# A change to a kernel

A Trainium2 kernel in raw Bass. Each change is traced through the code before it is run; then its result is given, and at the end why.

## The inputs

From the reference program:

~~~python
D_MODEL = 1024
BATCH = 1
SEQ = 128
DEPTH = 2
DEC_BATCH = 1
DEC_SEQ = 256
PAST_LEN = 128
GRID_W = 64
EPS = 1e-6
N_MOD = 6
POOL_GROUPS = 4
POOL_WINDOWS = (2, 4, 8, 16)
POOL_DIM = D_MODEL // 2
POOL_GROUP_DIM = POOL_DIM // POOL_GROUPS
ATT_HEADS = 4
ATT_QK_DIM = 64
ATT_V_DIM = 2 * ATT_QK_DIM
ATT_QK_TOTAL = ATT_HEADS * 2 * ATT_QK_DIM
ATT_DIM = ATT_HEADS * ATT_V_DIM
ROPE_BASE = 10000.0
Q_BLOCK = 128
SSD_DIM = D_MODEL // 2
SSD_HEAD_DIM = 64
SSD_HEADS = SSD_DIM // SSD_HEAD_DIM
SSD_GROUPS = 2
SSD_STATE = 128
SSD_CONV_W = 3
SSD_CHUNK = 128
SSD_XBC_DIM = SSD_DIM + 2 * SSD_GROUPS * SSD_STATE
MIX_DIM = POOL_DIM + ATT_DIM + SSD_DIM
IN_SIZES = (POOL_DIM, ATT_QK_TOTAL, ATT_QK_TOTAL, ATT_DIM, SSD_DIM, SSD_XBC_DIM, 2 * SSD_HEADS)
IN_DIM = sum(IN_SIZES)
FFN_DIM = ((8 * D_MODEL // 3 + 127) // 128) * 128
FFN_CONV_W = 3
kernel_name = 'hybrid_flow_prefix_trunk'
~~~

The reference program's inputs, by name, type and shape:

~~~text
x_prompt: float32 [1, 128, 1024]
x_sample: float32 [1, 256, 1024]
c: float32 [1, 1024]
cache_attn_k: float32 [1, 2, 128, 4, 2, 64]
cache_attn_v: float32 [1, 2, 128, 4, 128]
state_ssd: float32 [1, 2, 2, 8, 64, 128]
c_ctx: float32 [1024]
w_mod: float32 [2, 1024, 6144]
b_mod: float32 [2, 6144]
norm1_g: float32 [2, 1024]
w_in: float32 [2, 1024, 3600]
pool_w: float32 [2, 4, 128, 128]
pool_scale: float32 [2, 512]
att_lambda: float32 [2, 4, 64]
att_subln_g: float32 [2, 128]
ssd_conv_w: float32 [2, 3, 1024]
ssd_conv_b: float32 [2, 1024]
ssd_dt_bias: float32 [2, 2, 8]
ssd_A_log: float32 [2, 2, 8]
ssd_D: float32 [2, 8]
ssd_norm_g: float32 [2, 512]
w_gate: float32 [2, 1024, 3072]
b_gate: float32 [2, 3072]
w_branch: float32 [2, 1536, 1024]
w_out: float32 [2, 1024, 1024]
norm2_g: float32 [2, 1024]
ffn_w_up: float32 [2, 1024, 5632]
ffn_conv_w: float32 [2, 3, 5632]
ffn_conv_b: float32 [2, 5632]
ffn_w_down: float32 [2, 2816, 1024]
final_norm_g: float32 [1024]
~~~

## The kernel

This version passes the check below. Parts that the changes do not touch are left out, as marked.

~~~python
from contextlib import ExitStack
import numpy as np
import concourse.bass as bass
from concourse import mybir
F32 = mybir.dt.float32
F32R = mybir.dt.float32r
ALU = mybir.AluOpType
ACT = mybir.ActivationFunctionType
AX = mybir.AxisListType
P = 128
D = 1024
KT = D // P
DEPTH = 2
SEQ, LAT, PAST = 128, 256, 128
# ... lines 15 to 17 left out
T = CTX0 + SEQ
SEGS = ((0, LAT), (CTX0, T))
(A0, A1), (B0, B1) = SEGS
CHUNK0 = (0, P, CTX0)
NCH = 3
HEADS = 4
# ... lines 24 to 30 left out
FFN = ((8 * D // 3 + 127) // 128) * 128
FT = FFN // P
NEG = -1e30
TINY = 1e-37
XBC, UU, QQ, KK, VV, ZZ, GATE, BRANCH, OUT, UP, DOWN = (
    "xbc", "u", "q", "k", "v", "z", "gate", "branch", "out", "up", "down")
GROUPS = ([(XBC, j) for j in range(8)] + [(UU, j) for j in range(4)] + [(QQ, j) for j in range(4)]
# ... lines 38 to 40 left out
NG = len(GROUPS)
G_OF = {g: i for i, g in enumerate(GROUPS)}
BANKS = 4
LN_EXP = "natural_log_exp_and_others"
TANH_EXP = "exp_and_others"
DOWN_CUTS = ((0, 8), (8, 15), (15, FT))
UNITS = ([(XBC, j, 0) for j in range(8)] + [(UU, j, 0) for j in range(4)] + [(QQ, j, 0) for j in range(4)]
# ... lines 48 to 51 left out
NU = len(UNITS)
U_OF = {u: i for i, u in enumerate(UNITS)}
AHEAD = 3
NRAW, NMOD, NHL = 4, 2, 3
JOINT = 3
LEFT = (KT - 2) * P
POOLED_SQ = KT - 2
MODT = 6 * KT
# ... lines 60 to 86 left out
def updates(u):
    kind, _j, part = UNITS[u]
    return kind == OUT or kind == DOWN and part == 2
def closing_unit(g):
    kind, j = GROUPS[g]
# ... lines 92 to 94 left out
def done_after(u):
    kind, j, part = UNITS[u]
# ... lines 97 to 153 left out
NATT = HEADS * NCH
# ... lines 155 to 166 left out
Y_PAIRS = (KT - 2) // 2
Y_POOL = KT - 2
# ... lines 169 to 173 left out
def norm_number(l, nth):
    return 2 * l + nth - 1
def count(l, per, i):
    return l * per + i + 1
class Steps:
    def __init__(self, eng, sem):
        self.eng, self.sem, self.n = eng, sem, 0
    def then(self, ins):
        ins.then_inc(self.sem, 1)
        self.n += 1
        self.eng.wait_ge(self.sem, self.n)
def tables():
# ... lines 186 to 220 left out
    part, way, head = i // 16 % 2, i // 8 % 2, i % 8
# ... lines 222 to 225 left out
def build(nc, wstream, whead, par, bias, tab, xs, xp, cvec, cvec_rows, kc, vc, st0, fng, y, newk, newv, news):
    ctx = ExitStack()
    with ctx:
        def sb(name, shape, dt=F32, where=ctx):
            return where.enter_context(nc.sbuf_tensor(name, shape, dt))
        def sem(name):
            return ctx.enter_context(nc.semaphore(name))
        raw = sb("raw", [P, NRAW, P * KT])
        rawm = sb("rawm", [P, NMOD, P * KT])
        wh = sb("wh", [P, NHL, P * KT], F32R)
        wl = sb("wl", [P, NHL, P * KT], F32R)
# ... lines 237 to 249 left out
        with ExitStack() as a:
            ah = sb("ah", [P, FT, T], F32R, where=a)
            al = sb("al", [P, FT, T], F32R, where=a)
# ... lines 253 to 276 left out
        with ExitStack() as a:
# ... lines 278 to 282 left out
            part = sb("part", [P, 4 * P], where=a)
        with ExitStack() as a:
            yt = sb("yt", [P, KT, T], where=a)
# ... lines 286 to 295 left out
        th = sb("th", [P, 2, T])
        with ExitStack() as a:
            bd = sb("bd", [P, 4, P], F32R, where=a)
        sqa = sb("sqa", [P, T])
        rs = sb("rs", [P, T])
# ... lines 301 to 303 left out
        mod = sb("mod", [P, MODT, 2])
# ... lines 305 to 330 left out
        fg = sb("fg", [P, KT])
        bm = sb("bm", [P, NBIAS])
        selr = sb("selr", [P, 4], F32R)
        acc_all = ctx.enter_context(nc.psum_tensor("acc", [P, BANKS, 512], F32))
        acc = [acc_all[:, i, :] for i in range(BANKS)]
        rows_ps = acc_all[:, :, :].rearrange("p (v i) c -> p v (i c)", v=2)
        misc = ctx.enter_context(nc.psum_tensor("misc", [P, 512], F32))
        mix5 = ctx.enter_context(nc.psum_tensor("mix5", [P, 512], F32))
# ... lines 339 to 341 left out
        end_state = [b[:, :, :].rearrange("p a t -> p (a t)")[:, 0:4 * P] for b in (th, cv)]
        head_bank = [(mix7, mix5)[p % 2][:, 8 * (p // 2):8 * (p // 2) + 8] for p in range(KT // 2)]
        wt_bank = (acc[3], misc[:, :])
        mz = misc[:, 0:T]
        SUM_BANKS = (misc, mix5)
        ring = [cv[:, 0, :], cv[:, 1, :], th[:, 0, :], th[:, 1, :]]
# ... lines 348 to 354 left out
        ident, ones, le, ge, gt, lt = (tab_(n) for n in ("ident", "ones", "le", "ge", "gt", "lt"))
# ... lines 356 to 370 left out
        par_in = [sem(f"par_in{l}") for l in range(DEPTH)]
# ... lines 372 to 380 left out
        unit_used = sem("unit_used")
# ... lines 382 to 385 left out
        crow_ready = sem("crow_ready")
        cs_ready = sem("cs_ready")
        cs_tanh = sem("cs_tanh")
        cs_half = sem("cs_half")
        wt_done = sem("wt_done")
        wt_in = sem("wt_in")
        misc_done = sem("misc_done")
        att_ss = sem("att_ss")
        z_ss = sem("z_ss")
        zeroed = sem("zeroed")
# ... lines 396 to 401 stand in the diff
        rs_half = sem("rs_half")
        full_half = sem("full_half")
        h_full = sem("h_full")
        h_hi = sem("h_hi")
        h_lo = sem("h_lo")
        x_new = sem("x_new")
        cv_init = sem("cv_init")
        cv_done = sem("cv_done")
        cv_tanh = sem("cv_tanh")
        cv_out = sem("cv_out")
# ... lines 412 to 467 left out
        y_scaled = sem("y_scaled")
        y_ready = sem("y_ready")
        y_pooled = sem("y_pooled")
        y_out = sem("y_out")
# ... lines 472 to 477 left out
        NFULL = F_FF + FT
# ... lines 479 to 482 left out
        def wait_lo(eng, n):
            on_pool, number = lo_number(n)
            eng.wait_ge(pool_lo_done if on_pool else lo_done, number)
        def group_done(eng, l, g):
            eng.wait_ge(unit_used, count(l, NU, closing_unit(g)))
        def group_read(eng, l, g):
            kind, j = GROUPS[g]
            s_, per, i = {XBC: (cv_done, NCONV, j), UP: (cv_done, NCONV, 8 + j), UU: (u_in, 4, j), QQ: (qk_in, 8, j),
                          KK: (qk_in, 8, HEADS + j), VV: (v_in, NCH, j), ZZ: (z_done, 4, j), GATE: (g_done, 24, j),
                          BRANCH: (gb_done, 24, j), OUT: (x_new, 16, j), DOWN: (x_new, 16, KT + j)}[kind]
            eng.wait_ge(s_, count(l, per, i))
        def misc_read(eng, l, i):
            if i == 0 or i == M_N2:
                eng.wait_ge(rs_ready, count(l, 2, i == M_N2))
            elif i == M_DT:
                eng.wait_ge(dt_in, l + 1)
            elif i == M_DTT:
                eng.wait_ge(dt_raw, l + 1)
            elif i == M_SM:
                eng.wait_ge(sm_done, l + 1)
            elif i < M_ATT:
                eng.wait_ge(op_done, count(l, 4, i - M_PW))
            elif i < M_SSD:
# ... lines 506 to 510 left out
        def _(sp):
            sp.dma_start(cs[:, :], cvec).then_inc(cs_in, 16)
            sp.dma_start(bm[:, :], bias).then_inc(cs_in, 16)
            sp.dma_start(tb[:, 0:TAB_FIRST], tab[:, 0:TAB_FIRST]).then_inc(ones_in, 16)
            def load_head(j):
                sp.dma_start(head[:, 2 * j:2 * j + 2, :], whead[j].rearrange("p (a c) -> p a c", a=2)) \
                    .then_inc(head_in[j], 16)
            load_head(0)
            sp.dma_start(x[:, :, 0:LAT], xs).then_inc(x_in, 16)
            sp.dma_start(x[:, :, CTX0:T], xp).then_inc(x_in, 16)
            load_head(1)
            for i, (l, kind, u) in enumerate(STREAM):
                if i == JOINT:
                    for j in range(2, KT):
                        load_head(j)
                    sp.dma_start(prm[:, :], par[0]).then_inc(par_in[0], 16)
                if i == JOINT + 1:
                    sp.dma_start(tb[:, TAB_FIRST:NTAB], tab[:, TAB_FIRST:NTAB]).then_inc(tab_in, 16)
                if kind == "w":
                    if l or u >= NRAW:
                        wait_lo(sp, l * NU + u - NRAW)
                    sp.dma_start(raw[:, raw_slot(u), 0:COLS[u]], wstream[i, :, 0:COLS[u]]) \
                        .then_inc(raw_in[raw_slot(u)], 16)
                else:
                    n = MOD_NO[l, u]
# ... lines 536 to 549 stand in the diff
            nc.gpsimd.memset(cpad[:, :, :], 0.0).then_inc(zeroed, 1)
            def sum_square(j, n):
                if j >= POOLED_SQ:
                    return
                pool.wait_ge(sq_done, KT + (KT - 1) * n + j + 1)
                if j == 0:
                    nc.gpsimd.tensor_copy(sqa[:, :], th[:, 0, :]).then_inc(sq_sum, 1)
                else:
                    pool.wait_ge(sq_sum, POOLED_SQ * n + j)
                    nc.gpsimd.tensor_tensor(sqa[:, :], sqa[:, :], th[:, j % 2, :], ALU.add).then_inc(sq_sum, 1)
# ... lines 560 to 564 left out
            def lo(l, u):
                pool.wait_ge(hi_done, count(l, NU, u))
                s, n = (l * NU + u) % NHL, COLS[u]
                nc.gpsimd.tensor_tensor(wl[:, s, 0:n], raw[:, raw_slot(u), 0:n], wh[:, s, 0:n].bitcast(F32),
                                        ALU.subtract).then_inc(pool_lo_done, 1)
            def clear_pads(l):
                if l:
                    group_done(pool, l - 1, NG - 1)
# ... lines 573 to 577 left out
            def pooling(l, j):
# ... lines 579 to 582 left out
                step.then(nc.gpsimd.tensor_tensor(tmp[0][:, 1:UW], ut[:, j, 0:UW - 1], ut[:, j, 1:UW], ALU.add))
                lo, cur = 1, 0
                for i in range(j):
# ... lines 586 to 588 left out
                    step.then(nc.gpsimd.tensor_tensor(tmp[1 - cur][:, lo:hi], tmp[cur][:, lo - s:hi - s],
                                                      tmp[cur][:, lo + s:hi + s], ALU.add))
# ... lines 591 to 593 left out
                for (a, b), u0 in zip(SEGS, (ULAT, UCTX)):
                    n = b - a
                    step.then(nc.gpsimd.tensor_scalar(out[:, a:b], win[:, u0:u0 + n], 1.0 / WINDOWS[j], None, ALU.mult))
                    nc.gpsimd.tensor_tensor(out[:, a:a + PADL], win[:, u0:u0 + PADL], edge[:, j, 0, :], ALU.mult)
                    step.then(nc.gpsimd.tensor_tensor(out[:, b - PADL:b], win[:, u0 + n - PADL:u0 + n],
                                                      edge[:, j, 1, :], ALU.mult))
                    ins = nc.gpsimd.tensor_tensor(out[:, a:b], out[:, a:b], ut[:, j, u0:u0 + n], ALU.subtract)
                    if a == 0:
                        step.then(ins)
# ... lines 603 to 605 left out
            pool.dma_start(fg[:, :], fng).then_inc(fg_in, 16)
            for l in range(DEPTH):
# ... lines 608 to 612 left out
                for u in range(NU):
# ... lines 614 to 629 left out
                    if u == MIX0 + NATT + 2:
                        pool.wait_ge(av_done, count(l, NATT, NATT - 1))
# ... lines 632 to 639 left out
                    if BRANCH0 + 5 <= u < BRANCH0 + 9:
                        for j in (2 * (u - BRANCH0 - 5), 2 * (u - BRANCH0 - 5) + 1):
                            pool.wait_ge(gb_done, count(l, 24, KT + j))
                            nc.gpsimd.tensor_tensor(gates[:, j, :], gates[:, j, :], gates[:, KT + j, :], ALU.add) \
# ... lines 644 to 647 left out
                        pool.dma_start(crow_late[:, :, :], cvec_rows).then_inc(crow_in, 16)
                    if OUT0 <= u < UP0:
                        if u == OUT0:
                            pool.wait_ge(misc_done, count(l, NMISC, 0))
                        sum_square(u - OUT0, norm_number(l, 1))
                    if u == DOWN0 + 2 and l + 1 < DEPTH:
                        pool.wait_ge(h_full, count(l, NFULL, NFULL - 1))
                        load_params(l + 1)
                    if u >= DOWN0 and UNITS[u][2] == 2:
                        if u == DOWN0 + 2:
# ... lines 658 to 665 stand in the diff
        @block.tensor
        def _(pe):
            mm = nc.tensor.matmul
            def mean_squares(l, i):
                n = norm_number(l, i == M_N2)
                misc_turn(l, i)
                pe.wait_ge(sq_sum, POOLED_SQ * (n + 1))
                for (a0, a1), bank in zip(SEGS, SUM_BANKS):
                    mm(bank[:, a0:a1], ones, sqa[:, a0:a1], start=True, stop=False)
                pe.wait_ge(sq_done, KT + (KT - 1) * (n + 1))
                for (a0, a1), bank in zip(SEGS, SUM_BANKS):
                    mm(bank[:, a0:a1], ones, th[:, (KT - 2) % 2, a0:a1], start=False, stop=False)
                pe.wait_ge(sq_last, 2 * n + 1)
                mm(mz[:, A0:A1], ones, th[:, (KT - 1) % 2, A0:A1], start=False, stop=True).then_inc(sum_half, 1)
                pe.wait_ge(sq_last, 2 * n + 2)
                mm(mix5[:, B0:B1], ones, th[:, (KT - 1) % 2, B0:B1], start=False, stop=True).then_inc(misc_done, 1)
# ... lines 682 to 684 left out
            def conditioning_rows():
                for v in range(2):
                    for k in range(KT):
                        last = mm(acc[2 * v + k // 4][:, P * (k % 4):P * (k % 4) + P],
                                  cpad[:, k, v:v + 1].to_broadcast([P, P]), ident, start=True, stop=True)
                    last.then_inc(rows_made, 1)
            def head_transposes(j):
                n = PE_SCALE.index(j)
                pe.wait_ge(head_in[j], 16)
                if n == 0:
                    pe.wait_ge(crow_ready, 2)
                    pe.wait_ge(rs_ready, 1)
# ... lines 697 to 729 left out
            def first_joint():
                def weights(i, k):
                    return wh[:, i, P * k:P * k + P], wl[:, i, P * k:P * k + P]
                def high_products(k, i):
                    w1, w2 = weights(i, k)
# ... lines 735 to 775 left out
                low_product(k, 0).then_inc(unit_used, 1)
                for i in range(1, JOINT):
# ... lines 778 to 780 left out
                    low_product(k, i).then_inc(unit_used, 1)
            def first_squares():
                for j in range(KT):
                    pe.wait_ge(sq_done, j + 1)
                    last = mm(mz, ones, sq0[:, j, :], start=(j == 0), stop=(j == KT - 1))
                last.then_inc(misc_done, 1)
            def misc_turn(l, i):
                if i:
                    misc_read(pe, l, i - 1)
                elif l:
                    misc_read(pe, l - 1, NMISC - 1)
            def three(out, sh, sl, mhi, mlo, start, stop):
                mm(out, sh, mhi, start=start, stop=False)
                mm(out, sh, mlo, start=False, stop=False)
                return mm(out, sl, mhi, start=False, stop=stop)
            def unit(l, u):
                kind, j, part = UNITS[u]
                s = (l * NU + u) % NHL
                wait_lo(pe, l * NU + u)
                def blk(b):
                    return wh[:, s, P * b:P * b + P], wl[:, s, P * b:P * b + P]
                def open_bank(g):
                    if g >= BANKS:
                        group_read(pe, l, g - BANKS)
                    return acc[g % BANKS]
                if kind == VV:
                    for c in range(NCH):
                        g = G_OF[(VV, c)]
                        bank = acc[g % BANKS] if part else open_bank(g)
                        tok = slice(CHUNK0[c], CHUNK0[c] + P)
                        for kk in range(2):
                            k = 2 * part + kk
                            wsl = slice(4 * P * kk, 4 * P * kk + 4 * P)
                            last = three(bank[:, :], hh[:, k, tok], hl[:, k, tok], wh[:, s, wsl], wl[:, s, wsl],
                                         k == 0, k == KT - 1)
                elif kind == BRANCH:
                    b = j // KT
                    src = ((hh, hl, 0), (hh, hl, 4), (osh, osl, 0))[b]
                    for jj in range(2):
                        g = G_OF[(BRANCH, j + jj)]
                        bank = open_bank(g)
                        for k in range(4):
                            if jj == 0 and j % KT == 0:
                                pe.wait_ge(h_lo, count(l, NSPLIT, (SP_OP, SP_OT, SP_Z)[b] + k))
                            w1, w2 = blk(4 * jj + k)
                            last = three(bank[:, 0:T], w1, w2, src[0][:, src[2] + k, :], src[1][:, src[2] + k, :],
# ... lines 827 to 829 left out
                elif kind == DOWN:
                    g = G_OF[(DOWN, j)]
                    k0, k1 = DOWN_CUTS[part]
                    bank = open_bank(g) if part == 0 else acc[g % BANKS]
                    for k in range(k0, k1):
                        if j == 0:
                            pe.wait_ge(h_lo, count(l, NSPLIT, SP_FF + k))
                        w1, w2 = blk(k - k0)
                        last = three(bank[:, 0:T], w1, w2, ah[:, k, :], al[:, k, :], k == 0, k == FT - 1)
                else:
                    g = G_OF[(kind, j)]
                    bank = open_bank(g)
                    first = SP_MG if (kind, j) == (OUT, 0) else None
                    srch, srcl = (mh, ml) if kind == OUT else (hh, hl)
                    late = (KT - 2, KT - 1) if first is not None else ()
                    for k in range(KT - len(late)):
                        if first is not None:
                            pe.wait_ge(h_lo, count(l, NSPLIT, first + k))
                        w1, w2 = blk(k)
                        last = three(bank[:, 0:T], w1, w2, srch[:, k, :], srcl[:, k, :], k == 0, k == KT - 1)
                    for k in late:
                        pe.wait_ge(h_hi, count(l, NSPLIT, first + k))
                        w1, w2 = blk(k)
                        mm(bank[:, 0:T], w1, srch[:, k, :], start=False, stop=False)
                        mm(bank[:, 0:T], w2, srch[:, k, :], start=False, stop=False)
                    for k in late:
# ... lines 856 to 861 stand in the diff
                for i in range(JOINT):
                    wait_lo(pe, l * NU + u0 + i)
                    g = G_OF[(kind, i)]
                    if g >= BANKS:
                        group_read(pe, l, g - BANKS)
                    banks.append(acc[g % BANKS])
                def weights(i, k):
                    s = (l * NU + u0 + i) % NHL
                    return wh[:, s, P * k:P * k + P], wl[:, s, P * k:P * k + P]
                def product(i, k):
                    w1, w2 = weights(i, k)
                    return three(banks[i][:, 0:T], w1, w2, hh[:, k, :], hl[:, k, :], k == 0, k == KT - 1)
                for k in range(KT - 2):
                    pe.wait_ge(h_hi, count(l, NSPLIT, split0 + k))
                    for i in range(JOINT):
                        w1, w2 = weights(i, k)
                        mm(banks[i][:, 0:T], w1, hh[:, k, :], start=(k == 0), stop=False)
                        mm(banks[i][:, 0:T], w2, hh[:, k, :], start=False, stop=False)
# ... lines 880 to 887 left out
                w1, w2 = weights(0, KT - 1)
                mm(banks[0][:, 0:T], w1, hh[:, KT - 1, :], start=False, stop=False)
                mm(banks[0][:, 0:T], w2, hh[:, KT - 1, :], start=False, stop=False)
                pe.wait_ge(h_lo, count(l, NSPLIT, split0 + KT - 1))
                mm(banks[0][:, 0:T], w1, hl[:, KT - 1, :], start=False, stop=True).then_inc(unit_used, 1)
                for i in range(1, JOINT):
                    product(i, KT - 2)
                    product(i, KT - 1).then_inc(unit_used, 1)
            def time_steps(l):
                misc_turn(l, M_DT)
# ... lines 898 to 904 left out
                last.then_inc(misc_done, 1)
            def time_transposes(l):
                misc_turn(l, M_DTT)
# ... lines 908 to 910 left out
                last.then_inc(misc_done, 1)
            def cumulative(l):
                misc_turn(l, M_SM)
# ... lines 914 to 916 left out
                for i, (m_, d) in enumerate(((le, 0), (ge, 1), (gt, 0), (lt, 1))):
                    mm(mz[:, n * i:n * i + n], m_, a3[:, :, SSD_H * d:SSD_H * d + SSD_H], start=True, stop=True)
                mm(mz[:, 4 * n:6 * n], ones, adt[:, :], start=True, stop=True)
# ... lines 920 to 923 left out
                last.then_inc(misc_done, 1)
            def scores(l, i):
                h, t = divmod(i, NCH)
                nk, k0 = (PAST + LAT, 0) if t < 2 else (SEQ, PAST + CTX0)
# ... lines 928 to 931 left out
                if i:
                    pe.wait_ge(exp_done, count(l, NATT, i - 1))
# ... lines 934 to 938 left out
            def transposes(l, i):
                n = 3 if i % NCH < 2 else 1
                pe.wait_ge(a_done, count(l, NATT, i))
                if i:
                    pe.wait_ge(at_done, count(l, NATT, i - 1))
                elif l == 0:
                    pe.wait_ge(scale_ready, KT // 2)
                for b in range(n):
                    last = nc.tensor.transpose(mix7[:, P * b:P * b + P], pr[:, i % 2, 0, P * b:P * b + P], ident)
                last.then_inc(tr_done, 1)
            def values(l, i):
# ... lines 950 to 952 left out
                pe.wait_ge(at_done, count(l, NATT, i))
                pe.wait_ge(exp_done, count(l, NATT, min(i + 1, NATT - 1)))
                if i:
                    pe.wait_ge(o_done, count(l, NATT, i - 1))
# ... lines 957 to 961 left out
            def chunk(l, c):
                tok = slice(CHUNK0[c], CHUNK0[c] + P)
                pe.wait_ge(cv_out, count(l, 8 + FT, 7))
                if c:
                    pe.wait_ge(xt_in, count(l, NCH, c - 1))
                else:
                    pe.wait_ge(o_done, count(l, NATT, NATT - 1))
# ... lines 969 to 976 left out
            def chunk_state(l, k):
# ... lines 978 to 981 left out
                else:
                    pe.wait_ge(at_done, count(l, NATT, NATT - 1))
# ... lines 984 to 987 left out
            def rows(l, y_):
# ... lines 989 to 995 left out
                for d, bank in enumerate((mix5, mix6)):
                    w = 2 * g + d
                    last = mm(bank[:, :], selr[32 * c:32 * c + 32, w:w + 1].to_broadcast([32, P]),
                              bd[32 * c:32 * c + 32, :, :].rearrange("p i t -> p (i t)"), start=True, stop=True)
                last.then_inc(bc_done, 1)
            def scan_out(l, y_):
# ... lines 1002 to 1008 left out
                for i in range(4):
                    h = 4 * g + i
                    out = mix7[64 * (i % 2):64 * (i % 2) + 64, P * (i // 2):P * (i // 2) + P]
                    hs = slice(SSD_P * h, SSD_P * h + SSD_P)
                    ms = slice(P * i, P * i + P)
                    terms = [(xt[:, c, hs], ee[:, 0, ms])]
                    if c < 2:
                        terms += [(hst[:, (0, 3)[d] if c == 0 else (2, 1)[d], hs], eb[:, d, ms]) for d in range(2)]
                    for n, (s_, m_) in enumerate(terms):
                        last = mm(out, s_, m_, start=(n == 0), stop=(n == len(terms) - 1))
                last.then_inc(y_done, 1)
# ... lines 1020 to 1029 stand in the diff
                    time_transposes(l)
                if s == 3:
                    cumulative(l)
                if SLOT_PW <= s < SLOT_PW + 4:
                    j = s - SLOT_PW
                    misc_turn(l, M_PW + j)
                    pe.wait_ge(pooled, count(l, 4, j))
                    mm(mz, prm_("plw", P * j, P), gates[:, 16 + j, :], start=True, stop=True).then_inc(misc_done, 1)
                if SLOT_X <= s < SLOT_X + NCH:
                    if s == SLOT_X:
                        pe.wait_ge(exp_done, count(l, NATT, NATT - 1))
                    chunk(l, s - SLOT_X)
                if SLOT_A <= s < SLOT_A + HEADS:
                    h = s - SLOT_A
                    misc_turn(l, M_ATT + h)
                    pe.wait_ge(osq_done, l + 1)
                    mm(mz, ones, rst[:, h, :], start=True, stop=True).then_inc(misc_done, 1)
# ... lines 1047 to 1052 left out
                if SLOT_RMS <= s < SLOT_RMS + 2:
                    g = s - SLOT_RMS
                    misc_turn(l, M_SSD + g)
                    pe.wait_ge(zsq_done, 2 * l + g + 1)
                    mm(mz, ones, rst[:, 2 * g, :], start=True, stop=False)
                    mm(mz, ones, rst[:, 2 * g + 1, :], start=False, stop=True).then_inc(misc_done, 1)
# ... lines 1059 to 1064 left out
            head_sums(0)
            first_joint()
            for l in range(DEPTH):
                if l:
                    mean_squares(l, 0)
                    fill_gap()
                for u in range(NU):
                    if u in (0, UP0):
                        if u:
                            mean_squares(l, M_N2)
# ... lines 1075 to 1085 stand in the diff
            step = Steps(act, act_step)
            eps = tab_("eps")
            def hi(l, u):
                act.wait_ge(raw_in[raw_slot(u)], raw_value(l, u))
                if l * NU + u in BEHIND:
                    s = (l * NU + u) % NHL
                    act.wait_ge(joint_left, BEHIND.index(l * NU + u) + 1)
                    af(wh[:, s, 0:LEFT], raw[:, raw_slot(u), 0:LEFT], ACT.Copy).then_inc(hi_left, 1)
                    act.wait_ge(unit_used, l * NU + u - NHL + 1)
                    af(wh[:, s, LEFT:D], raw[:, raw_slot(u), LEFT:D], ACT.Copy).then_inc(hi_done, 1)
                    return
                if l * NU + u >= NHL:
                    act.wait_ge(unit_used, l * NU + u - NHL + 1)
                s, n = (l * NU + u) % NHL, COLS[u]
                af(wh[:, s, 0:n], raw[:, raw_slot(u), 0:n], ACT.Copy).then_inc(hi_done, 1)
            def inv_rms(l, i, n):
                if i == 0 and l == 0:
                    act.wait_ge(misc_done, count(l, NMISC, i))
                    step.then(af(rs[:, :], mz, ACT.Ln, bias=eps, scale=1.0 / n))
                    af(rs[:, :], rs[:, :], ACT.Exp, scale=-0.5).then_inc(rs_ready, 1)
# ... lines 1106 to 1110 left out
                act.wait_ge(sum_half, norm_number(l, i == M_N2) + 1)
                step.then(af(rs[:, A0:A1], mz[:, A0:A1], ACT.Ln, bias=eps, scale=1.0 / n))
                af(rs[:, A0:A1], rs[:, A0:A1], ACT.Exp, scale=-0.5).then_inc(rs_half, 1)
                act.wait_ge(misc_done, count(l, NMISC, i))
                step.then(af(rs[:, B0:B1], mix5[:, B0:B1], ACT.Ln, bias=eps, scale=1.0 / n))
                af(rs[:, B0:B1], rs[:, B0:B1], ACT.Exp, scale=-0.5).then_inc(rs_ready, 1)
# ... lines 1117 to 1120 left out
            def ahead(l, u):
                n = l * NU + u + AHEAD
                if n < DEPTH * NU:
                    hi(n // NU, n % NU)
            def affine(b, scale, shift0, j):
                for v, (a0, a1) in enumerate(SEGS):
                    last = af(b[:, a0:a1], b[:, a0:a1], ACT.Identity, bias=mod[:, shift0 + j, v:v + 1],
                              scale=scale[:, j, v:v + 1])
                step.then(last)
# ... lines 1130 to 1137 left out
            def head_part(p):
# ... lines 1139 to 1142 left out
                af(part[:, 0:n], mix6[:, 0:n], ACT.Copy).then_inc(part_in, 1)
# ... lines 1144 to 1178 left out
            def norm(l, nth):
                scale, shift0 = (sc2, 3 * KT) if nth else (sc1, 0)
                for j in range(KT):
                    b = ring[j % 4]
                    if j == 0:
                        act.wait_ge(full_half, norm_number(l, nth) + 1)
# ... lines 1185 to 1208 left out
            def square(n, j):
                act.wait_ge(x_new, KT * n + j + 1)
                if j >= 2:
                    act.wait_ge(sq_sum, POOLED_SQ * n + j - 1)
                af(th[:, j % 2, :], x[:, j, :], ACT.Square).then_inc(sq_done, 1)
            def evac(l, g):
                kind, j = GROUPS[g]
                bank = acc[g % BANKS]
                group_done(act, l, g)
                if kind in (XBC, UP):
# ... lines 1219 to 1226 left out
                    else:
                        act.wait_ge(cv_out, count(l, 8 + FT, j - 2 if kind == XBC else 8 + j // 2 - 1))
                    af(cv[:, b_, :], bank[:, 0:T], ACT.Identity, bias=prm_(b, tile), scale=prm_(w, 3 * tile + 1)) \
                        .then_inc(cv_init, 1)
                elif kind == UU:
                    act.wait_ge(pads, l + 1)
                    af(ut[:, j, ULAT:ULAT + LAT], bank[:, 0:LAT], ACT.Copy)
                    af(ut[:, j, UCTX:UCTX + SEQ], bank[:, CTX0:T], ACT.Copy).then_inc(u_in, 1)
                elif kind in (QQ, KK):
                    dst = qt[:, j, :] if kind == QQ else kt_[:, j, PAST:PAST + T]
                    af(dst, bank[:, 0:T], ACT.Copy).then_inc(qk_in, 1)
                elif kind == VV:
                    af(vv[:, 1 + j, :], bank[:, :], ACT.Copy).then_inc(v_in, 1)
                elif kind == ZZ:
                    if j < 2:
                        act.wait_ge(cv_out, count(l, 8 + FT, 7))
                    else:
                        act.wait_ge(z_done, count(l, 4, j - 2))
                    af(th[:, j % 2, :], bank[:, 0:T], ACT.Tanh, scale=0.5).then_inc(z_tanh, 1)
                elif kind == GATE:
# ... lines 1247 to 1250 left out
                    af(gates[:, j, :], bank[:, 0:T], ACT.Tanh, bias=bgh[:, j:j + 1], scale=0.5).then_inc(g_done, 1)
            def conv_silu(l, g):
                kind, j = GROUPS[g]
                n = j if kind == XBC else 8 + j
                if kind == XBC or kind == UP and j % 2 == 0:
# ... lines 1256 to 1259 left out
                    af(th[:, b_, :], cv[:, b_, :], ACT.Tanh).then_inc(cv_tanh, 1)
            def probabilities(l, i):
                nk = PAST + LAT if i % NCH < 2 else SEQ
                act.wait_ge(nm_done, count(l, NATT, i))
                if i >= 2:
                    act.wait_ge(tr_done, count(l, NATT, i - 2))
                    act.wait_ge(a_done, count(l, NATT, i - 2))
# ... lines 1267 to 1270 left out
            def mixers(l, s):
                if 1 <= s < NATT + 1:
                    i = s - 1
                    n = P * (3 if i % NCH < 2 else 1)
                    act.wait_ge(tr_done, count(l, NATT, i))
                    if i >= 2:
                        act.wait_ge(av_done, count(l, NATT, i - 2))
                    af(at_[:, i % 2, 0:n], mix7[:, 0:n], ACT.Copy).then_inc(at_done, 1)
                if 2 <= s < NATT + 2:
                    i = s - 2
                    h, t = divmod(i, NCH)
                    act.wait_ge(av_done, count(l, NATT, i))
                    if s < NATT:
                        act.wait_ge(nm_done, count(l, NATT, s))
# ... lines 1285 to 1287 left out
                if s == 0:
                    act.wait_ge(misc_done, count(l, NMISC, M_DT))
# ... lines 1290 to 1297 left out
                if s == SLOT_X:
                    act.wait_ge(o_done, count(l, NATT, NATT - 1))
                    act.wait_ge(a_done, count(l, NATT, NATT - 1))
                    act.wait_ge(av_done, count(l, NATT, NATT - 1))
# ... lines 1302 to 1309 left out
                if SLOT_A <= s < SLOT_A + HEADS:
# ... lines 1311 to 1315 left out
                    act.wait_ge(misc_done, count(l, NMISC, M_ATT + h))
# ... lines 1317 to 1343 left out
                if SLOT_RMS <= s < SLOT_RMS + 2:
                    g = s - SLOT_RMS
                    act.wait_ge(misc_done, count(l, NMISC, M_SSD + g))
# ... lines 1347 to 1358 left out
            for j in range(KT):
                af(sq0[:, j, :], x[:, j, :], ACT.Square).then_inc(sq_done, 1)
            act.preload_act_table_set(LN_EXP)
            act.wait_ge(ones_in, 16)
            for l in range(DEPTH):
# ... lines 1364 to 1373 left out
                for u in range(NU):
# ... lines 1375 to 1402 left out
                    for g in done:
# ... lines 1404 to 1408 left out
                        if kind in (OUT, DOWN):
                            if j < KT - 1:
                                square(2 * l + (kind == DOWN), j)
                            if kind == DOWN and l + 1 == DEPTH and j < KT - 1:
# ... lines 1413 to 1415 left out
                                af(yt[:, j, :], x[:, j, :], ACT.Copy, scale=fg[:, j:j + 1]).then_inc(y_scaled, 1)
# ... lines 1417 to 1437 left out
        def _(dve):
            ts, tt, stt = nc.vector.tensor_scalar, nc.vector.tensor_tensor, nc.vector.scalar_tensor_tensor
            step = Steps(dve, dve_step)
            def lo(l, u):
# ... lines 1442 to 1453 left out
                tt(wl[:, s, 0:n], raw[:, raw_slot(u), 0:n], wh[:, s, 0:n].bitcast(F32), ALU.subtract).then_inc(lo_done, 1)
            def low(l, i, dst, src, high_):
                dve.wait_ge(h_hi, count(l, NSPLIT, i))
                tt(dst, src, high_.bitcast(F32), ALU.subtract).then_inc(h_lo, 1)
# ... lines 1458 to 1461 left out
            def norm(l, nth):
                split0, shift0 = (SP_N2, 3 * KT) if nth else (SP_N1, 0)
                def full(j):
                    if j < 2:
                        dve.wait_ge(prescaled, 2 * norm_number(l, nth) + j + 1)
                        if j == 0:
                            dve.wait_ge(rs_half, norm_number(l, nth) + 1)
                            tt(ring[0][:, A0:A1], ring[0][:, A0:A1], rs[:, A0:A1], ALU.mult).then_inc(full_half, 1)
                            dve.wait_ge(rs_ready, 2 * l + nth + 1)
                            tt(ring[0][:, B0:B1], ring[0][:, B0:B1], rs[:, B0:B1], ALU.mult).then_inc(h_full, 1)
                            return
                        tt(ring[j], ring[j], rs[:, :], ALU.mult).then_inc(h_full, 1)
# ... lines 1474 to 1476 left out
                    tt(ring[j % 4], x[:, j, :], rs[:, :], ALU.mult).then_inc(h_full, 1)
# ... lines 1478 to 1493 left out
            def first_full(j):
                if j >= 4:
                    dve.wait_ge(h_lo, count(0, NSPLIT, SP_N1 + j - 4))
                tt(ring[j % 4], x[:, j, :], rs[:, :], ALU.mult).then_inc(h_full, 1)
# ... lines 1498 to 1547 left out
            def head_scale(p):
                j0, j1 = 2 * p, 2 * p + 2
                bank = head_bank[p].rearrange("p (t v) -> p t v", v=2)
# ... lines 1551 to 1555 left out
                for t, tiles in ((0, [j0, j0 + 1]), (2, on_pe)):
                    if tiles:
                        a0, a1 = tiles[0], tiles[-1] + 1
# ... lines 1559 to 1580 left out
            def taps(l, g):
# ... lines 1582 to 1586 left out
                bank = acc[g % BANKS]
# ... lines 1588 to 1595 left out
            def conv_result(l, g):
                kind, j = GROUPS[g]
                if kind == XBC:
                    dve.wait_ge(cv_tanh, count(l, 8 + FT, j))
                    stt(out=xbc[:, j, :], in0=th[:, j % 2, :], scalar=1.0, in1=cv[:, j % 2, :], op0=ALU.add,
                        op1=ALU.mult).then_inc(cv_out, 1)
                elif j % 2 == 0:
                    dve.wait_ge(cv_tanh, count(l, 8 + FT, 8 + j // 2))
                    stt(out=th[:, 0, :], in0=th[:, 0, :], scalar=1.0, in1=cv[:, 0, :], op0=ALU.add,
                        op1=ALU.mult).then_inc(cv_out, 1)
                else:
                    dve.wait_ge(cv_out, count(l, 8 + FT, 8 + j // 2))
                    dve.wait_ge(cv_done, count(l, NCONV, 8 + j))
                    tt(cv[:, 1, :], th[:, 0, :], cv[:, 1, :], ALU.mult).then_inc(h_full, 1)
            def rotate(l, kind, j):
# ... lines 1611 to 1617 left out
                tt(dst, dst, b, ALU.add).then_inc(qk_done, 1)
            def branch(l, g):
# ... lines 1620 to 1627 left out
                stt(out=gates[:, j, :], in0=gates[:, j, :], scalar=1.0, in1=acc[g % BANKS][:, 0:T],
                    op0=ALU.add, op1=ALU.mult).then_inc(gb_done, 1)
                if b == 2:
# ... lines 1631 to 1634 left out
                    tt(cv[:, j % 2, :], gates[:, jj, :], gates[:, j, :], ALU.add).then_inc(h_full, 1)
                    low_merged.append(jj)
            def update(l, g):
# ... lines 1638 to 1640 left out
                for v, (a0, a1) in enumerate(SEGS):
# ... lines 1642 to 1649 left out
                    else:
                        step.then(last)
                        dve.wait_ge(sq_sum, POOLED_SQ * (n + 1))
                    tt(th[:, j % 2, a0:a1], x[:, j, a0:a1], x[:, j, a0:a1], ALU.mult).then_inc(sq_last, 1)
                if j < KT - 1:
                    last.then_inc(x_new, 1)
            def softmax_max(l, i):
                nk = PAST + LAT if i % NCH < 2 else SEQ
                dve.wait_ge(s_done, count(l, NATT, i))
                nc.vector.reduce_max(mxb[:, i % 2, 0:1], mix5[:, 0:nk], AX.X)
                step.then(nc.vector.reduce_max(mxb[:, i % 2, 1:2], mix6[:, 0:nk], AX.X))
                if i >= 2:
                    dve.wait_ge(exp_done, count(l, NATT, i - 2))
                ts(nmb[:, i % 2, :], mxb[:, i % 2, :], -SCALE, None, ALU.mult).then_inc(nm_done, 1)
            def softmax_mix(l, i):
                nk = PAST + LAT if i % NCH < 2 else SEQ
                dve.wait_ge(exp_done, count(l, NATT, i))
# ... lines 1667 to 1670 left out
                stt(out=p0, in0=p0, scalar=rcp[:, 0:1], in1=p1, op0=ALU.mult, op1=ALU.add).then_inc(a_done, 1)
            def weighted(l, k):
# ... lines 1673 to 1680 left out
                tt(xw[:, :].rearrange("p (h q) -> p h q", h=SSD_H), xt[:, c, :].rearrange("p (h q) -> p h q", h=SSD_H),
                   w_.unsqueeze(2).to_broadcast([P, SSD_H, SSD_P]), ALU.mult).then_inc(xw_done, 1)
            def enter_state(l, k):
# ... lines 1684 to 1690 left out
                tt(hst[:, 2 + k, :], hst[:, 2 + k, :], mix7[:, :], ALU.add).then_inc(st_done, 1)
# ... lines 1692 to 1732 left out
            def mixers_a(l, s):
                if s < NATT:
                    softmax_max(l, s)
                if s == 1:
                    dve.wait_ge(misc_done, count(l, NMISC, M_DTT))
# ... lines 1738 to 1742 left out
                if s == 3:
                    dve.wait_ge(misc_done, count(l, NMISC, M_SM))
                    nc.vector.tensor_copy(sm[:, :], mz[:, 0:144])
                    step.then(nc.vector.tensor_copy(csh_[0:96, :], mz[0:96, 2 * P:3 * P]))
                    tt(csl[0:96, :], mz[0:96, 2 * P:3 * P], csh_[0:96, :].bitcast(F32), ALU.subtract).then_inc(sm_done, 1)
                if SLOT_PW <= s < SLOT_PW + 4:
                    j = s - SLOT_PW
                    dve.wait_ge(misc_done, count(l, NMISC, M_PW + j))
# ... lines 1751 to 1769 left out
            def block_diagonal(l, i):
# ... lines 1771 to 1774 left out
                stt(out=bd[0:96, i, :], in0=csh_[0:96, :].bitcast(F32), scalar=heads[0:96, i:i + 1],
                    in1=bd[0:96, i, :].bitcast(F32), op0=ALU.mult, op1=ALU.add).then_inc(bd_done, 1)
# ... lines 1777 to 1834 left out
            stt(out=cpad[:, :, 0:2], in0=cst[:, :].rearrange("p (k v) -> p k v", v=2), scalar=1.0,
                in1=csh[:, :].rearrange("p (k v) -> p k v", v=2), op0=ALU.add, op1=ALU.mult).then_inc(cs_ready, 1)
            for l in range(DEPTH):
                if l == 0:
# ... lines 1839 to 1845 left out
                    dve.wait_ge(rs_ready, 1)
# ... lines 1847 to 1875 left out
                for u in range(NU):
                    if u == UP0:
                        norm(l, 1)
                    if u == PREP and l + 1 < DEPTH:
# ... lines 1880 to 1890 left out
                    for g in done:
                        if GROUPS[g][0] in (XBC, UP):
                            group_done(dve, l, g)
# ... lines 1894 to 1904 left out
                        ahead(l, u)
                    for g in done:
                        kind, j = GROUPS[g]
                        if kind in (XBC, UP):
                            conv_result(l, g)
                            if kind == UP and j % 2:
                                low(l, SP_FF + j // 2, al[:, j // 2, :], cv[:, 1, :], ah[:, j // 2, :])
                        if kind in (QQ, KK) and j == 0:
                            rotate(l, kind, 0)
                        if kind == ZZ:
# ... lines 1915 to 1921 stand in the diff
                        low(l, SP_MG + jj, ml[:, jj, :], cv[:, jj % 2, :], mh[:, jj, :])
                    if MIX0 <= u <= MIX0 + SLOT_RMS + 1:
                        mixers_b(l, u - MIX0)
                    if updates(u) or last_merged:
                        ahead(l, u)
                    if u == LATE_ROWS - 1:
                        rows_silu(2 * l + 1, crow_late, junk_late)
                    if u == ROWS_FFN:
                        rows_silu(2 * l + 2, crow, junk_front)
                    modulation(l, u)
                    if u == MIX0 - 1:
                        summed(l, MOD_HEAD, MOD_HEAD + KT)
                        step.then(ts(g1h[:, :, :], mod[:, 2 * KT:3 * KT, :], 0.5, None, ALU.mult))
                    if u == LATE_DONE:
                        summed(l, 4 * KT, MOD_G2)
                        scale_of(sc2, prm_("n2g", 0, KT), 4 * KT).then_inc(scale_ready, 1)
                    if u == OUT_MODS[-1]:
# ... lines 1939 to 1952 stand in the diff
    c0 = {UU: 0, QQ: 512, KK: 1024, VV: 1536, ZZ: 2048, XBC: 2560}
    w_in, w_gate, w_branch, w_out, w_up, w_down = (_tiles(w) for w in (w_in, w_gate, w_branch, w_out, w_up, w_down))
    out = {}
    for what, n in [("mod", m) for m in range(MODT)] + [("w", u) for u in range(NU)]:
        if what == "mod":
            a = w_mod[:, P * n:P * n + P].T
        else:
            kind, j, part = UNITS[n]
            col = slice(P * j, P * j + P)
            if kind == VV:
                a = w_in[:, 2 * part:2 * part + 2, c0[VV]:c0[VV] + 4 * P]
            elif kind in c0:
                a = w_in[:, :, c0[kind] + P * j:c0[kind] + P * j + P]
            elif kind == GATE:
                a = w_gate[:, :, col]
            elif kind == BRANCH:
# ... lines 1969 to 1971 left out
            elif kind == OUT:
                a = w_out[:, :, col]
            elif kind == UP:
                t = j // 2 + FT * (j % 2)
                a = w_up[:, :, P * t:P * t + P]
            else:
                a = w_down[:, DOWN_CUTS[part][0]:DOWN_CUTS[part][1], col]
        out[what, n] = a.reshape(P, -1)
    return out
def kernel(**inputs):
# ... lines 1982 to 1988 left out
    par = np.zeros((DEPTH, P, NPAR), np.float32)
    for l in range(DEPTH):
# ... lines 1991 to 2009 left out
    units = [_stream(*(v[k][l] for k in ("w_in", "w_gate", "w_branch", "w_out", "ffn_w_up", "ffn_w_down", "w_mod")))
             for l in range(DEPTH)]
# ... lines 2012 to 2045 left out
    yt = res["out_y_dram"].transpose(2, 1, 0).reshape(T, D)
# ... lines 2047 to 2050 left out
~~~

## The check

Each version is built for the chip and then run in the instruction-level simulator with its race detector on. The run must end, and the outputs must be finite and agree with the reference within bounds. A version can fail by a data race, a semaphore race, a deadlock, NaN or inf, wrong values, a read of memory that it has not written, or a refusal by the build. The simulator fills memory that was never written with NaN and refuses most reads of bytes that still belong to an earlier tile. The race detector takes semaphore waits and drains, with what follows from them, as order. Queue order serves between TensorE's matmuls and transposes, except in the row-tile case below; on another engine it does not order a compute instruction's write after an earlier compute instruction's read, whatever the distance. It also counts as data races, when nothing orders them, two engines on one PSUM bank and 32-partition quadrant, reads included; two matmuls from different row tiles of one tiling mode into one bank and quadrant; and two Pool instructions in which different Q7 cores both read or both write the same 16 partitions, the cores being counted from each operand's start partition. A wait on an engine's compute instruction covers its earlier compute instructions. Most reads of SBUF or PSUM bytes last written under another tensor's name are refused, padding included.

## Change 1, to the kernel above

~~~diff
--- before.py
+++ after.py
@@ -396,6 +396,7 @@
         sq_done = sem("sq_done")
         sq_sum = sem("sq_sum")
         sq_last = sem("sq_last")
+        tail_lat = sem("tail_lat")
         prescaled = sem("prescaled")
         rs_ready = sem("rs_ready")
         sum_half = sem("sum_half")
@@ -536,14 +537,21 @@
                     if n >= NMOD:
                         sp.wait_ge(mod_used, n - NMOD + 1)
                     sp.dma_start(rawm[:, n % NMOD, :], wstream[i, :, :]).then_inc(mod_in[n % NMOD], 16)
+            def store(j0, j1, v):
+                a0, a1 = SEGS[v]
+                sp.dma_start(y[:, j0:j1, a0:a1], yt[:, j0:j1, a0:a1]).then_inc(y_out, 16)
             for i in range(Y_PAIRS):
                 sp.wait_ge(y_ready, i + 1)
-                sp.dma_start(y[:, 2 * i:2 * i + 2, :], yt[:, 2 * i:2 * i + 2, :]).then_inc(y_out, 16)
+                store(2 * i, 2 * i + 2, 0)
             sp.wait_ge(y_pooled, 1)
-            sp.dma_start(y[:, Y_POOL, :], yt[:, Y_POOL, :]).then_inc(y_out, 16)
             sp.wait_ge(y_ready, Y_PAIRS + 1)
-            sp.dma_start(y[:, KT - 1, :], yt[:, KT - 1, :]).then_inc(y_out, 16)
-            sp.wait_ge(y_out, 16 * (Y_PAIRS + 2))
+            store(Y_POOL, KT, 0)
+            sp.wait_ge(y_ready, Y_PAIRS + 3)
+            store(0, 3, 1)
+            sp.wait_ge(y_pooled, 2)
+            sp.wait_ge(y_ready, Y_PAIRS + 4)
+            store(3, KT, 1)
+            sp.wait_ge(y_out, 16 * (Y_PAIRS + 3))
         @block.gpsimd
         def _(pool):
             step = Steps(pool, pool_step)
@@ -658,8 +666,10 @@
                             pool.wait_ge(misc_done, count(l, NMISC, M_N2))
                         sum_square(UNITS[u][1], norm_number(l + 1, 0))
             pool.wait_ge(y_scaled, Y_POOL + 1)
-            pool.wait_ge(rs_ready, 2 * DEPTH + 1)
-            nc.gpsimd.tensor_tensor(yt[:, Y_POOL, :], yt[:, Y_POOL, :], rs[:, :], ALU.mult).then_inc(y_pooled, 1)
+            for v, (a0, a1) in enumerate(SEGS):
+                pool.wait_ge((rs_half, rs_ready)[v], 2 * DEPTH + v)
+                nc.gpsimd.tensor_tensor(yt[:, Y_POOL, a0:a1], yt[:, Y_POOL, a0:a1], rs[:, a0:a1], ALU.mult) \
+                    .then_inc(y_pooled, 1)
             pool.wait_ge(st_out, 32 * DEPTH)
             pool.wait_ge(k_out, 16 * DEPTH)
             pool.wait_ge(v_out, 16 * DEPTH)
@@ -856,6 +866,43 @@
                         pe.wait_ge(h_lo, count(l, NSPLIT, first + k))
                         last = mm(bank[:, 0:T], blk(k)[0], srcl[:, k, :], start=False, stop=(k == KT - 1))
                 last.then_inc(unit_used, 1)
+            def last_group(l):
+                n, g, u0 = norm_number(l + 1, 0), NG - 1, U_OF[(DOWN, KT - 1, 0)]
+                def products(v, part):
+                    a0, a1 = SEGS[v]
+                    bank = acc[(g + v) % BANKS]
+                    k0, k1 = DOWN_CUTS[part]
+                    s = (l * NU + u0 + part) % NHL
+                    for k in range(k0, k1):
+                        w1, w2 = (t[:, s, P * (k - k0):P * (k - k0) + P] for t in (wh, wl))
+                        last = three(bank[:, a0:a1], w1, w2, ah[:, k, a0:a1], al[:, k, a0:a1], k == 0, k == FT - 1)
+                    return last
+                def sums(v):
+                    a0, a1 = SEGS[v]
+                    mm(SUM_BANKS[v][:, a0:a1], ones, sqa[:, a0:a1], start=True, stop=False)
+                    mm(SUM_BANKS[v][:, a0:a1], ones, th[:, (KT - 2) % 2, a0:a1], start=False, stop=False)
+                def last_sum(v):
+                    a0, a1 = SEGS[v]
+                    pe.wait_ge(sq_last, 2 * n + 1 + v)
+                    return mm(SUM_BANKS[v][:, a0:a1], ones, th[:, (KT - 1) % 2, a0:a1], start=False, stop=True)
+                group_read(pe, l, g - BANKS)
+                for part in range(3):
+                    wait_lo(pe, l * NU + u0 + part)
+                    last = products(0, part)
+                    if part < 2:
+                        last.then_inc(unit_used, 1)
+                last.then_inc(tail_lat, 1)
+                group_read(pe, l, g + 1 - BANKS)
+                products(1, 0)
+                misc_turn(l + 1, 0)
+                pe.wait_ge(sq_sum, POOLED_SQ * (n + 1))
+                pe.wait_ge(sq_done, KT + (KT - 1) * (n + 1))
+                sums(0)
+                last_sum(0).then_inc(sum_half, 1)
+                products(1, 1)
+                products(1, 2).then_inc(unit_used, 1)
+                sums(1)
+                last_sum(1).then_inc(misc_done, 1)
             def joint(l, u0, split0):
                 kind = UNITS[u0][0]
                 banks = []
@@ -1020,10 +1067,10 @@
             def mixers(l, s):
                 if 2 <= s < NATT + 2:
                     values(l, s - 2)
+                if 1 <= s < NATT + 1:
+                    transposes(l, s - 1)
                 if s < NATT:
                     scores(l, s)
-                if 1 <= s < NATT + 1:
-                    transposes(l, s - 1)
                 if s == 0:
                     time_steps(l)
                 if s == 1:
@@ -1075,11 +1122,13 @@
                             fill_gap()
                         if l or u:
                             joint(l, u, SP_N2 if u else SP_N1)
+                    elif l + 1 == DEPTH and u >= NU - 3:
+                        if u == NU - 3:
+                            last_group(l)
                     elif u not in (1, 2, UP0 + 1, UP0 + 2):
                         unit(l, u)
                     if MIX0 <= u <= MIX0 + SLOT_RMS + 1:
                         mixers(l, u - MIX0)
-            mean_squares(DEPTH, 0)
         @block.scalar
         def _(act):
             af = nc.scalar.activation
@@ -1915,7 +1964,7 @@
                             dve.wait_ge(z_tanh, count(l, 4, j))
                             stt(out=zz[:, j, :], in0=th[:, j % 2, :], scalar=1.0, in1=acc[g % BANKS][:, 0:T],
                                 op0=ALU.add, op1=ALU.mult).then_inc(z_done, 1)
-                        if kind in (OUT, DOWN):
+                        if kind in (OUT, DOWN) and (l, g) != (DEPTH - 1, NG - 1):
                             update(l, g)
                     while low_merged:
                         jj = low_merged.pop(0)
@@ -1939,14 +1988,39 @@
                         summed(l, 3 * KT, 4 * KT)
                     if u == G2_LAST[l]:
                         summed(l, MOD_G2, MODT)
+            def last_update(v):
+                a0, a1 = SEGS[v]
+                j, n = KT - 1, 2 * (DEPTH - 1) + 1
+                if v:
+                    group_done(dve, DEPTH - 1, NG - 1)
+                else:
+                    dve.wait_ge(tail_lat, 1)
+                step.then(stt(out=x[:, j, a0:a1], in0=acc[(NG - 1 + v) % BANKS][:, a0:a1], scalar=mod[:, 5 * KT + j, v:v + 1],
+                              in1=x[:, j, a0:a1], op0=ALU.mult, op1=ALU.add))
+                if v == 0:
+                    dve.wait_ge(sq_sum, POOLED_SQ * (n + 1))
+                tt(th[:, j % 2, a0:a1], x[:, j, a0:a1], x[:, j, a0:a1], ALU.mult).then_inc(sq_last, 1)
+            def weighted_tiles(v, j0, j1):
+                a0, a1 = SEGS[v]
+                dve.wait_ge(y_scaled, j1)
+                b = yt[:, j0:j1, a0:a1]
+                tt(b, b, rs[:, a0:a1].unsqueeze(1).to_broadcast([P, j1 - j0, a1 - a0]), ALU.mult).then_inc(y_ready, 1)
+            def last_tile(v):
+                a0, a1 = SEGS[v]
+                stt(out=yt[:, KT - 1, a0:a1], in0=x[:, KT - 1, a0:a1], scalar=fg[:, KT - 1:KT], in1=rs[:, a0:a1],
+                    op0=ALU.mult, op1=ALU.mult).then_inc(y_ready, 1)
             dve.wait_ge(fg_in, 16)
+            last_update(0)
+            dve.wait_ge(rs_half, 2 * DEPTH)
+            weighted_tiles(0, 0, 2)
+            weighted_tiles(0, 2, 4)
+            last_update(1)
+            weighted_tiles(0, 4, 6)
+            last_tile(0)
             dve.wait_ge(rs_ready, 2 * DEPTH + 1)
-            for i in range(Y_PAIRS):
-                dve.wait_ge(y_scaled, 2 * i + 2)
-                b = yt[:, 2 * i:2 * i + 2, :]
-                tt(b, b, rs[:, :].unsqueeze(1).to_broadcast([P, 2, T]), ALU.mult).then_inc(y_ready, 1)
-            stt(out=yt[:, KT - 1, :], in0=x[:, KT - 1, :], scalar=fg[:, KT - 1:KT], in1=rs[:, :], op0=ALU.mult,
-                op1=ALU.mult).then_inc(y_ready, 1)
+            last_tile(1)
+            weighted_tiles(1, 0, 3)
+            weighted_tiles(1, 3, 6)
 def _tiles(a):
     return a.reshape(-1, P, a.shape[-1]).transpose(1, 0, 2)
 def _stream(w_in, w_gate, w_branch, w_out, w_up, w_down, w_mod):
~~~

### Trace

1. The hunks in order.
   - Semaphores: `tail_lat` is added.
   - SP: the `y` stores are split by segment through `store`; waits on `y_ready`, `y_pooled`, `y_out`.
   - Pool: the multiply of `yt[:, Y_POOL]` is split by segment; waits on `rs_half` and `rs_ready`.
   - PE: `last_group` is added, using `acc[g % 4]`, `acc[(g+1) % 4]`, misc, mix5, `unit_used`, `tail_lat`, `sum_half`, `misc_done`.
   - PE `mixers`: `transposes(s-1)` moves ahead of `scores(s)` (mix7, mix5/mix6).
   - PE main loop: the last three units go to `last_group`, and `mean_squares(DEPTH, 0)` is removed.
   - DVE: the last `update` is skipped; `last_update`, `weighted_tiles` and `last_tile` are added.

2. Constants. FFN = 2816, so FT = 22 and `DOWN_CUTS` is (0,8), (8,15), (15,22). The segments have 256 and 128 columns if CTX0 is 256 (its line is left out). The visible group kinds and counts total 135, so g = 134 if the order is the natural one: bank 2 for segment 0 and bank 3 for segment 1. In `last_group`, l = 1 and n = `norm_number(2, 0)` = 3.

3. Are both accumulator banks free? `group_read(pe, l, g - BANKS)` waits for the reader of group 130, DOWN 3, in bank 2. `group_read(pe, l, g + 1 - BANKS)` waits for group 131, DOWN 4, the last user of bank 3. Groups 132 and 133 use banks 0 and 1. Both waits are on `x_new` from DVE updates that stay in the loop, so neither bank has a pending reader.

4. Weights and accumulation. The three units occupy three different slots of NHL = 3. Parts 0 and 1 increment `unit_used` although segment 1 still needs their slots. Could a later `hi` overwrite them? `ahead` stops at `n < DEPTH * NU`, and these are the last units, so no load follows. Each segment starts with `k == 0` in its own bank and stops at k = 21; the misc matmuls in between clear only their own bank. `ah` and `al` were awaited on PE at j == 0. The `unit_used` total stays at three for these units, which is what `group_done(..., NG - 1)` needs.

5. The sums. `misc_turn(l + 1, 0)` is the same turn the removed `mean_squares(DEPTH, 0)` took. It is followed by `sq_sum` 24 and `sq_done` 8 + 7*4 = 36, then `sq_last` 7 for misc and 8 for mix5. Three earlier norms gave `sq_last` 6, and `last_update` adds two. `sum_half` reaches 4 and `misc_done` gets its one increment. ACT's visible `inv_rms` waits for `norm_number + 1` = 4, then `misc_done`, so both counts agree. While ACT reads misc, PE writes bank 3 and mix5, never misc.

6. Is there a cycle in the tail? DVE `last_update(0)` waits for `tail_lat` 1, emitted after segment 0 with no dependence on DVE's tail, and then `sq_sum` 24, which comes from Pool and ACT. It emits `sq_last` 7. PE then emits `sum_half`, ACT emits `rs_half` 4, and DVE continues. PE's `products(1,1)` and `(1,2)` wait on nothing further, so `unit_used` reaches its end. DVE `last_update(1)` then emits `sq_last` 8, PE ends the sum, and `rs_ready` reaches 5. No wait in this chain points backwards.

7. DVE hazards. Bank 2 is read after its last matmul's `tail_lat`, while PE writes bank 3. Bank 3 is read after `unit_used` ends, while PE has only mix5 left. The new `x` value goes through `step.then` before the square reads it. `th[:, 1, ...]` is overwritten only after `sq_sum` 24, so Pool's read of tile 5 is over. PE's later `sums(1)` reads `sqa` and `th[:, 0]`, which no visible later instruction writes. The missing `x_new` increment for the last tile: the visible squares and `group_read` calls never ask for it. The scalar `mod[:, 5 * KT + j]` is the sixth modulation, matching MODT = 6*KT; the original `update` operand line is left out. The PSUM operand is one input of the `stt`, which VectorE allows.

8. `rs`. ACT writes columns A and increments `rs_half`, then writes columns B. DVE and Pool read A after `rs_half` 4, and B after `rs_ready` 5 = `2 * DEPTH + 1`. Pool's expression gives 4 and 5 for v = 0 and 1. The byte ranges are disjoint, so ACT's later write does not meet the early readers.

9. The stores. `y_ready` grows: tiles 0-1 (1), 2-3 (2), 4-5 (3), tile 7 segment 0 (4), tile 7 segment 1 (5), tiles 0-2 segment 1 (6), tiles 3-5 segment 1 (7). Y_PAIRS = 3. SP waits for 1, 2, 3, then `y_pooled` 1 and 4, then 6 = `Y_PAIRS + 3`, then `y_pooled` 2 and 7. Every stored tile is covered. Six DMAs give 96 = `16 * (Y_PAIRS + 3)`, the only wait on `y_out`, so partial counts cannot mislead, as the Trainium skill's DMA page warns for shared semaphores. The in-place multiplies wait for `y_scaled` up to 6, and Pool for 7; ACT gives seven.

10. Does `yt` share bytes with something still live? It is allocated in a closed stack, so later tensors overlay it. ACT already scales tiles 0 to 6 into it in the DOWN phase. Only tile 7's segment 0 is written earlier than before, ahead of `rs_ready`. What overlays that tile is in left-out lines; the printed `th` and `sqa` come after ten left-out allocation lines.

11. The reordered mixers. `transposes(s-1)` waits for `a_done` of s-1 and `at_done` of s-2; `scores(s)` waits for `exp_done` of s-1. Could DVE sit in `softmax_max(l, s)`, which needs `s_done` from `scores(s)`, before producing `a_done` of s-1? `mixers_a(s)` opens with `softmax_max`. The call of `softmax_mix` is in left-out lines. If it is the same step's `mixers_b`, step s-1 has finished before `softmax_max(s)` and there is no cycle; if it came a step later, PE and DVE would wait on each other. The a/b split in one step, with the exponentials between, fits the first reading.

12. The rest of that reorder. ACT `mixers(s)` copies mix7 after `tr_done` of s-1 before its `nm_done` wait for s, so ACT does not need `scores(s)` first. The mix7 copy and scores in mix5/mix6 are in different banks. For i = 0 in layer 0, `scale_ready` 4 is produced by the head before the units. ACT's evacuation of `values` stays behind its explicit `nm_done` wait, so it did not depend on transposes following scores.

13. Weighing. No printed line yields a fault. The riskiest new access is the bank 2 read in `last_update(0)` beside PE's segment 1 products, closed by `acc[(g + v) % BANKS]` and `tail_lat`. The remaining doubt is a deadlock in the swapped attention order, resting on the unseen place of `softmax_mix`; a pass is the forecast.

Verdict before the run: it passes the check (chance of passing: 77 in 100).

### Result

The version passed the check. It also gave the right result on a Trainium2 chip.

## Why change 1 passed

A near version deadlocked:

~~~text
DeadlockException: Deadlock detected!
simulate(): machine quiescent with 13 timeline(s) still parked — deadlock:
  Core 0: PL is stuck at I-1123 (TensorTensor, kernel.py:671): rs_half (Sem156) is 4 and must be >= 5. Everything found on this core that adds to it has run; ACT I-11934 (Activation, kernel.py:1162) is the last in program order.
  Core 0: DVE is stuck at I-15451 (EventSemaphore, just before kernel.py:2007): rs_half (Sem156) is 4 and must be >= 5. Everything found on this core that adds to it has run; ACT I-11934 (Activation, kernel.py:1162) is the last in program order.
[cut]
~~~

From that version to this one:

~~~diff
--- before.py
+++ after.py
@@ -668,5 +668,5 @@
             pool.wait_ge(y_scaled, Y_POOL + 1)
             for v, (a0, a1) in enumerate(SEGS):
-                pool.wait_ge((rs_half, rs_ready)[v], 2 * DEPTH + 1)
+                pool.wait_ge((rs_half, rs_ready)[v], 2 * DEPTH + v)
                 nc.gpsimd.tensor_tensor(yt[:, Y_POOL, a0:a1], yt[:, Y_POOL, a0:a1], rs[:, a0:a1], ALU.mult) \
                     .then_inc(y_pooled, 1)
@@ -2012,5 +2012,5 @@
             dve.wait_ge(fg_in, 16)
             last_update(0)
-            dve.wait_ge(rs_half, 2 * DEPTH + 1)
+            dve.wait_ge(rs_half, 2 * DEPTH)
             weighted_tiles(0, 0, 2)
             weighted_tiles(0, 2, 4)
~~~

The easiest break was the different counts of `rs_half` and `rs_ready`. The first norm's branch, `if i == 0 and l == 0:`, shows an increment of `rs_ready` only. The split path, used for norm numbers 0 to 3, increments both: `rs_half` ends at 4 and `rs_ready` at 5.

This version waits for exactly those values: Pool uses `2 * DEPTH + v` (4 for segment 0, 5 for segment 1), and DVE uses `dve.wait_ge(rs_half, 2 * DEPTH)`. The near version asked 5 of `rs_half` in both places. Its message reports Pool and DVE stuck with `rs_half` at 4 needing 5, and every instruction found that adds to it already run. So the rule is that a wait must not exceed the total its increments can give; it comes from the code's counts and the message.

The other tail waits fit: `sq_last` reaches 8 and `y_ready` 7. Segment 1 goes to `acc[(g + v) % BANKS]`, so while DVE reads segment 0's bank 2, PE writes bank 3. The Trainium skill's PSUM page makes sharing a bank and quadrant an error.

The trace in hindsight. The forecast was right. Steps 6 and 8 decided it: they give `rs_half` 4, the value the near version's message bears out, and `rs_ready` 5. Step 10 is false at "Only tile 7's segment 0 is written earlier than before": `weighted_tiles` on segment 0 of tiles 0 to 5 also comes before DVE's `rs_ready` wait, and Pool writes tile 6's segment 0 after `rs_half`. ACT had already written those tiles, so no new overlay arises from them.

Step 3 rests on the group order, step 10 on the overlay and step 11 on where `softmax_mix` is called, all in left-out lines. The pass settles step 11's deadlock doubt and the overlay doubt for the simulator, and the chip run gave right results too.

To carry over. When a wait moves from a full-result semaphore to a half-result one, count every increment of each from the start, including branches that signal only one, and check the wait against the final total.
